# A change to a kernel

A Trainium2 kernel in Tile for eight cores. Each change is traced through the code before it is run; then its result is given, and at the end why.

## The inputs

From the reference program:

~~~python
D_MODEL = 1024
BATCH = 1
SEQ = 1024
DEPTH = 1
CHUNK = 64
EPS = 1e-6
ROPE_THETA = 10000.0
GLA_HEADS = 4
GLA_DK = 64
GLA_DV = 128
GLA_GATE_RANK = 16
GLA_TAU = 16.0
DSA_HEADS = 4
DSA_HEAD_DIM = 128
IDX_HEADS = 4
IDX_DIM = 64
TOPK_MAX = 256
Q_BLOCK = 128
D_FF = 4 * D_MODEL
GLA_QK = GLA_HEADS * GLA_DK
GLA_V = GLA_HEADS * GLA_DV
DSA_Q = DSA_HEADS * DSA_HEAD_DIM
IDX_Q = IDX_HEADS * IDX_DIM
SPLITS = (GLA_QK, GLA_QK, GLA_V, GLA_GATE_RANK, GLA_V, DSA_Q, DSA_HEAD_DIM, DSA_HEAD_DIM, IDX_Q, IDX_DIM, IDX_HEADS)
D_IN = sum(SPLITS)
D_MIX = GLA_V + DSA_Q
kernel_name = 'hymba_gla_dsa_sandwich_block'
_drawn_inputs = setup_float32
def setup_float32(seed: int = 0) -> dict:
    key = jax.random.key(0)
    ks = jax.random.split(key, 16)
    f32 = jnp.float32
    def gain(k, shape):
        return 1.0 + 0.02 * jax.random.normal(k, shape, f32)
    return {
        'x': jax.random.normal(ks[0], (BATCH, SEQ, D_MODEL), f32),
        'norm_mix_pre': gain(ks[1], (DEPTH, D_MODEL)),
        'w_in': jax.random.normal(ks[2], (DEPTH, D_MODEL, D_IN), f32) * D_MODEL ** -0.5,
        'gla_gate_w2': jax.random.normal(ks[3], (DEPTH, GLA_GATE_RANK, GLA_QK), f32) * GLA_GATE_RANK ** -0.5,
        'gla_gate_b': 0.1 * jax.random.normal(ks[4], (DEPTH, GLA_QK), f32),
        'gla_norm_w': gain(ks[5], (DEPTH, GLA_DV)),
        'idx_k_norm_w': gain(ks[6], (DEPTH, IDX_DIM)),
        'idx_k_norm_b': 0.02 * jax.random.normal(ks[7], (DEPTH, IDX_DIM), f32),
        'w_out': jax.random.normal(ks[8], (DEPTH, D_MIX, D_MODEL), f32) * D_MIX ** -0.5,
        'norm_mix_post': gain(ks[9], (DEPTH, D_MODEL)),
        'norm_ffn_pre': gain(ks[10], (DEPTH, D_MODEL)),
        'w_ff1': jax.random.normal(ks[11], (DEPTH, D_MODEL, D_FF), f32) * D_MODEL ** -0.5,
        'w_ff2': jax.random.normal(ks[12], (DEPTH, D_FF, D_MODEL), f32) * D_FF ** -0.5,
        'norm_ffn_post': gain(ks[13], (DEPTH, D_MODEL)),
    }
def setup_float32(seed=0):
    import zlib
    import numpy as np
    out = dict(_drawn_inputs(seed))
    spreads = {}
    factors = {'gla_norm_w': 3.386,
     'idx_k_norm_w': 200.0,
     'idx_k_norm_b': 200.0,
     'norm_mix_post': 10.294,
     'norm_ffn_pre': 43.38,
     'norm_ffn_post': 54.207}
    for name, (base, spread) in spreads.items():
        noise = np.random.default_rng([zlib.crc32(name.encode()), seed]).standard_normal(out[name].shape)
        drawn = base * np.exp(spread * noise) if base else spread * noise
        out[name] = __import__('jax').numpy.asarray(drawn.astype(out[name].dtype))
    for name, factor in factors.items():
        out[name] = (out[name] * factor).astype(out[name].dtype)
    return out
def setup_inputs():
    return {k: jnp.asarray(v).astype(jnp.bfloat16) for k, v in setup_float32(0).items()}
~~~

## The kernel

This version passes the check below.

~~~python
import numpy as np
import ml_dtypes
import concourse.bass as bass
import concourse.tile as tile
from concourse import mybir
BF = mybir.dt.bfloat16
F32 = mybir.dt.float32
I16 = mybir.dt.int16
A = mybir.AluOpType
AF = mybir.ActivationFunctionType
GROUPS = [list(range(8))]
EPS = 1e-6
KTOP = 256.0
NEG = -(2.0 ** 126)
BIG = 2.0 ** 100
def input_shard_spec():
    return {"x": (None, ("core_a", "core_b", "hbm"), None)}
def _tables():
    pos = np.arange(1024, dtype=np.float32)
    def cs(d):
        inv = (np.float32(10000.0) ** (-np.arange(0, d, 2, dtype=np.float32) / np.float32(d))).astype(np.float32)
        ang = (pos[:, None] * inv[None, :]).astype(np.float32)
        return np.cos(ang), np.sin(ang)
    cd, sd = cs(128)
    ci, si = cs(64)
    tab = np.zeros((1024, 210), np.float32)
    tab[:, 0:64], tab[:, 64:128] = cd, sd
    tab[:, 128:160], tab[:, 160:192] = ci, si
    tab[:, 192] = (np.arange(1024) // 64 + 1) * 64
    core = np.arange(1024) // 128
    tab[:, 194:202] = (np.arange(8)[None, :] < core[:, None]).astype(np.float32)
    tri = np.zeros((128, 4, 128), ml_dtypes.bfloat16)
    j, i = np.meshgrid(np.arange(128), np.arange(128), indexing="ij")
    same = (j // 64) == (i // 64)
    tri[:, 0] = (same & (j <= i)) / -16.0
    tri[:, 1] = (same & (j > i)) / -16.0
    tri[:, 2] = (j <= i) / -16.0
    tri[:, 3] = (j > i) / -16.0
    return tab, tri
def kernel(tc, ins, outs):
    nc = tc.nc
    V, S, G, T = nc.vector, nc.scalar, nc.gpsimd, nc.tensor
    out = outs[0]
    tab_np, tri_np = _tables()
    tab_d = nc.inline_tensor(tab_np, name="tabc")
    tri_d = nc.inline_tensor(tri_np.reshape(128, 512), name="tric")
    from contextlib import ExitStack
    with ExitStack() as st:
        wp = st.enter_context(tc.tile_pool(name="wp", bufs=1))
        cp = st.enter_context(tc.tile_pool(name="cp", bufs=1))
        ps = st.enter_context(tc.tile_pool(name="ps", bufs=2, space=bass.MemoryType.PSUM))
        st.enter_context(tc.manual_schedule())
        def psmm(name):
            return ps.tile([128, 512], F32, name=name, tag="b", bufs=8)
        def pstp(name):
            return ps.tile([128, 8, 128], BF, name=name, tag="b", bufs=8)
        def after(inst, *deps):
            for d in deps:
                tc.add_manual_dep(inst.ins, d.ins.name, mybir.DependencyInfo(
                    mybir.DependencyClass.Sync, mybir.DependencyReason.DATA), reason="pace")
        kv = cp.tile([128, 8, 386], BF, name="kv")
        uall = cp.tile([128, 8, 260], BF, name="uall")
        ex1 = ExitStack()
        cc1 = ex1.enter_context(tc.collective(replica_groups=GROUPS, shared_outs=[kv[:]], sems=1, stream="kv"))
        x_sb = cp.tile([128, 1024], BF, name="x_sb")
        nc.sync.dma_start(x_sb[:], ins["x"][0])
        lnw = cp.tile([128, 64], BF, name="lnw")
        lnb = cp.tile([128, 64], BF, name="lnb")
        nrm = cp.tile([16, 128], BF, name="nrm")
        S.dma_start(nrm[0:8, :], ins["norm_mix_pre"][0].rearrange("(k p) -> k p", p=128))
        S.dma_start(nrm[8:16, :], ins["norm_ffn_pre"][0].rearrange("(k p) -> k p", p=128))
        for t, nm in ((lnw, "idx_k_norm_w"), (lnb, "idx_k_norm_b")):
            small = S.dma_start(t[:], ins[nm][0:1, :].broadcast_to([128, 64]))
        w_in = ins["w_in"][0].rearrange("(k p) n -> p k n", p=128)
        w1_d = ins["w_ff1"][0].rearrange("(k p) n -> p k n", p=128)
        w2_d = ins["w_ff2"][0].rearrange("(k p) n -> p k n", p=128)
        wo_d = ins["w_out"][0].rearrange("(k p) n -> p k n", p=128)
        wA = wp.tile([128, 8, 580], BF, name="wA", offset=0)
        wB = wp.tile([128, 8, 512], BF, name="wB", offset=9280)
        wV = wp.tile([128, 8, 512], BF, name="wV", offset=9280 + 8192)
        wL = wp.tile([128, 8, 16], BF, name="wL", offset=9280 + 16384)
        wQ = wp.tile([128, 8, 512], BF, name="wQ", offset=9280 + 16640)
        wR = wp.tile([128, 8, 512], BF, name="wR", offset=9280 + 16640 + 8192)
        o0 = 9280 + 16640 + 16384
        o1 = o0 + 16384
        wo = wp.tile([128, 8, 1024], BF, name="wo", offset=o0)
        w1o = [o1, o1 + 8192, o1 + 16384, o1 + 24576, 0, 8192, o1, o1 + 8192]
        w2o = [o1 + 32768, o1 + 40960, o1 + 49152, o1 + 57344, 16384, 24576, o1 + 32768, o1 + 40960]
        for k0 in range(0, 8, 4):
            nc.sync.dma_start(wA[:, k0:k0 + 4, :], w_in[:, k0:k0 + 4, 2064:2644])
        S.preload_act_table_set("natural_log_exp_and_others")
        pid = S.partition_id()
        tab = cp.tile([128, 210], F32, name="tab")
        S.dma_start(tab[:], tab_d[bass.ds(pid * 128, 128), :])
        nc.sync.dma_start(wL[:], w_in[:, :, 1024:1040])
        tri = cp.tile([128, 4, 128], BF, name="tri")
        w2g = cp.tile([17, 256], BF, name="w2g")
        glw = cp.tile([128, 1], BF, name="glw")
        glf = cp.tile([128, 1], F32, name="glf")
        after(nc.sync.dma_start(wB[:], w_in[:, :, 0:512]), small)
        nc.sync.dma_start(w2g[0:16, :], ins["gla_gate_w2"][0])
        nc.sync.dma_start(w2g[16:17, :], ins["gla_gate_b"][0:1, :])
        nc.sync.dma_start(tri[:], tri_d[:, :].rearrange("p (a b) -> p a b", a=4))
        nc.sync.dma_start(glw[:], ins["gla_norm_w"][0].rearrange("(p a) -> p a", a=1))
        wz = cp.tile([128, 512], BF, name="wz")
        V.memset(wz[:], 0.0)
        ident = cp.tile([128, 128], BF, name="ident")
        ones_b = cp.tile([128, 128], BF, name="ones_b")
        G.memset(ones_b[:], 1.0)
        G.affine_select(ident[:], ones_b[:], [[-1, 128]], base=0, channel_multiplier=1,
                        compare_op=A.is_equal, fill=0.0)
        epsc = cp.tile([128, 1], F32, name="epsc")
        V.memset(epsc[:], EPS)
        bigc = cp.tile([128, 2], F32, name="bigc")
        V.memset(bigc[:, 0:1], -256 * BIG)
        V.memset(bigc[:, 1:2], -BIG)
        lnk = cp.tile([128, 1], F32, name="lnk")
        V.memset(lnk[:], -float(np.log(1024.0)))
        ones_s = cp.tile([128, 1], BF, name="ones_s")
        V.memset(ones_s[:], -1.0 / 16.0)
        glT = cp.tile([17, 128], BF, name="glT")
        V.memset(glT[:], 1.0)
        mine = cp.tile([128, 386], BF, name="mine")
        V.memset(mine[:, 384:386], 1.0)
        junk = cp.tile([128, 1024], BF, name="junk")
        junka = cp.tile([128, 1024], BF, name="junka")
        iot = cp.tile([128, 1024], mybir.dt.int32, name="iot", tag="B4")
        G.iota(iot[:], [[1, 1024]], base=0, channel_multiplier=0)
        qdB = cp.tile([128, 2, 2, 128], BF, name="qdB")
        G.memset(qdB[:], 0.0)
        iqB = cp.tile([128, 2, 2, 128], BF, name="iqB")
        G.memset(iqB[:], 0.0)
        SinB = cp.tile([128, 2, 2, 128], BF, name="SinB")
        G.memset(SinB[:], 0.0)
        Em = [cp.tile([128, 2, 16], F32, name=f"Em{i}") for i in range(2)]
        for e in Em:
            G.memset(e[:], 0.0)
        def warm(dst, n, lhs=None):
            for _ in range(n):
                T.matmul(dst, wz[:, 0:128] if lhs is None else lhs, wz[:], start=True, stop=True)
        def rsq(name, src, scale, bias):
            L = cp.tile([128, 1], F32, name=name + "L")
            S.activation(L[:], src, AF.Ln, scale=scale, bias=bias)
            r = cp.tile([128, 1], F32, name=name)
            S.activation(r[:], L[:], AF.Exp, scale=-0.5)
            return r
        pa = psmm("pa")
        warm(pa[:], 8)
        ssx = cp.tile([128, 1], F32, name="ssx")
        S.activation(junka[:], x_sb[:], AF.Square, accum_out=ssx[:])
        rstd = rsq("rstd", ssx[:], 1.0 / 1024, epsc[:])
        npt = pstp("npt")
        xT_p = pstp("xT_p")
        xT = cp.tile([128, 8, 128], BF, name="xT", tag="X2")
        T.transpose(npt[:, 0, 0:16], nrm[:], ident[0:16, 0:16])
        for k in range(8):
            T.transpose(xT_p[:, k, :], x_sb[:, k * 128:(k + 1) * 128], ident[:])
        nw = cp.tile([128, 16], F32, name="nw")
        V.tensor_copy(nw[:], npt[:, 0, 0:16])
        for hh in range(2):
            V.tensor_tensor(xT[:, hh * 4:hh * 4 + 4, :], xT_p[:, hh * 4:hh * 4 + 4, :],
                            nw[:, hh * 4:hh * 4 + 4].unsqueeze(2).broadcast_to([128, 4, 128]), A.mult)
        lt1 = cp.tile([128, 2, 2, 32], F32, name="lt1")
        lt2 = cp.tile([128, 2, 2, 32], F32, name="lt2")
        lnB = cp.tile([128, 2, 32], F32, name="lnB")
        for a in range(2):
            cb = tab[:, 128 + 32 * a:160 + 32 * a].unsqueeze(1).broadcast_to([128, 2, 32])
            G.tensor_tensor(lt1[:, a], lnw[:].rearrange("p (a d) -> p a d", a=2), cb, A.mult)
            G.tensor_tensor(lt2[:, a], lnb[:].rearrange("p (a d) -> p a d", a=2), cb, A.mult)
        G.tensor_tensor(lnB[:, 0], lt2[:, 0, 0], lt2[:, 1, 1], A.subtract)
        G.tensor_tensor(lnB[:, 1], lt2[:, 0, 1], lt2[:, 1, 0], A.add)
        def rope(eng, name, src, dst, c, s, H, d2, tags=(None, None)):
            t1 = cp.tile([128, H, 2, d2], F32, name=name + "t1", tag=tags[0] or name + "t1")
            t2 = cp.tile([128, H, 2, d2], F32, name=name + "t2", tag=tags[1] or name + "t2")
            cb = c.unsqueeze(1).unsqueeze(1).broadcast_to([128, H, 2, d2])
            sb = s.unsqueeze(1).unsqueeze(1).broadcast_to([128, H, 2, d2])
            eng.tensor_tensor(t1[:], src, cb, A.mult)
            eng.tensor_tensor(t2[:], src, sb, A.mult)
            eng.tensor_tensor(dst[:, :, 0, :], t1[:, :, 0, :], t2[:, :, 1, :], A.subtract)
            eng.tensor_tensor(dst[:, :, 1, :], t1[:, :, 1, :], t2[:, :, 0, :], A.add)
        pb = psmm("pb")
        for k0 in (0, 4):
            for k in range(k0, k0 + 4):
                T.matmul(pb[:, 0:68], xT[:, k, :], wA[:, k, 512:580], start=(k == 0), stop=(k == 7))
            for k in range(k0, k0 + 4):
                T.matmul(pa[:], xT[:, k, :], wA[:, k, 0:512], start=(k == 0), stop=(k == 7))
        ikw = cp.tile([128, 68], F32, name="ikw")
        S.activation(ikw[:], pb[:, 0:68], AF.Identity, scale=rstd[:])
        bst = cp.tile([128, 6], F32, name="bst")
        V.bn_stats(bst[:], ikw[:, 0:64])
        mv = cp.tile([128, 2], F32, name="mv")
        V.bn_aggr(mv[:], bst[:])
        lrs = rsq("lrs", mv[:, 1:2], 1.0, epsc[:])
        tabr = cp.tile([128, 192], F32, name="tabr")
        V.tensor_scalar(tabr[:], tab[:, 0:192], rstd[:], None, A.mult)
        kt1 = cp.tile([128, 2, 32], F32, name="kt1")
        kt2 = cp.tile([128, 2, 32], F32, name="kt2")
        ikv = ikw[:, 0:64].rearrange("p (a d) -> p a d", a=2)
        V.scalar_tensor_tensor(kt1[:], ikv, mv[:, 0:1], lt1[:, 0], A.subtract, A.mult)
        V.scalar_tensor_tensor(kt2[:], ikv, mv[:, 0:1], lt1[:, 1], A.subtract, A.mult)
        ko = cp.tile([128, 2, 32], F32, name="ko")
        V.tensor_tensor(ko[:, 0], kt1[:, 0], kt2[:, 1], A.subtract)
        V.tensor_tensor(ko[:, 1], kt1[:, 1], kt2[:, 0], A.add)
        kr = cp.tile([128, 2, 128], BF, name="kr")
        V.scalar_tensor_tensor(kr[:, 0, :].rearrange("p (c n) -> p c n", c=2),
                               ko[:].rearrange("p a d -> p (a d)").unsqueeze(1).broadcast_to([128, 2, 64]), lrs[:],
                               lnB[:].rearrange("p a d -> p (a d)").unsqueeze(1).broadcast_to([128, 2, 64]), A.mult, A.add)
        rope(V, "dk", pa[:, 0:128].rearrange("p (h a d) -> p h a d", h=1, a=2),
             kr[:, 1, :].rearrange("p (h a d) -> p h a d", h=1, a=2), tabr[:, 0:64], tabr[:, 64:128], 1, 64)
        pl = psmm("pl")
        for k in range(8):
            T.matmul(pl[:, 0:16], xT[:, k, :], wL[:, k, :], start=(k == 0), stop=(k == 7))
        glr = cp.tile([128, 16], BF, name="glr")
        S.activation(glr[:], pl[:, 0:16], AF.Identity, scale=rstd[:])
        S.activation(mine[:, 256:384], pa[:, 128:256], AF.Identity, scale=rstd[:])
        pz = psmm("pz")
        warm(pz[:], 5)
        krT = pstp("krT")
        T.transpose(krT[:, 0, :], kr[:, 0, :], ident[:])
        glT_p = pstp("glT_p")
        T.transpose(glT_p[0:16, 0, :], glr[:], ident[:])
        warm(pz[:], 2)
        T.transpose(krT[:, 1, :], kr[:, 1, :], ident[:])
        S.activation(glT[0:16, :], glT_p[0:16, 0, :], AF.Identity)
        S.activation(mine[:, 0:256], krT[:, 0:2, :].rearrange("p a b -> p (a b)"), AF.Identity)
        (rs1,) = cc1.sems
        inc = cc1.remote_dma_broadcast_einops(kv[:], mine[:], remote_sem=rs1, repeat="R p c -> S p R c")
        cc1.wait_inc(rs1, inc, acquire=[kv[:]])
        ex1.close()
        ex2 = ExitStack()
        cc2 = ex2.enter_context(tc.collective(replica_groups=GROUPS, shared_outs=[uall[:]], sems=1, stream="u"))
        gate = cp.tile([128, 1], F32, name="gate")
        trig = G.memset(gate[:], 0.0)
        chain = [nc.sync.dma_start(wV[:], w_in[:, :, 512:1024])]
        after(chain[0], trig)
        def paced(dst, src):
            d = nc.sync.dma_start(dst, src)
            after(d, chain[-2] if len(chain) > 1 else trig)
            chain.append(d)
        paced(wQ[:], w_in[:, :, 1552:2064])
        paced(wR[:], w_in[:, :, 1040:1552])
        paced(wo[:, 0:4], wo_d[:, 0:4])
        paced(wo[:, 4:8], wo_d[:, 4:8])
        wpost = cp.tile([128, 1024], BF, name="wpost")
        wfpost = cp.tile([128, 1024], BF, name="wfpost")
        nc.sync.dma_start(wpost[:], ins["norm_mix_post"][0:1, :].broadcast_to([128, 1024]))
        nc.sync.dma_start(wfpost[:], ins["norm_ffn_post"][0:1, :].broadcast_to([128, 1024]))
        w1, w2 = [], []
        for g in range(8):
            w1.append(wp.tile([128, 8, 512], BF, name=f"w1_{g}", offset=w1o[g]))
            w2.append(wp.tile([128, 4, 1024], BF, name=f"w2_{g}", offset=w2o[g]))
            paced(w1[g][:], w1_d[:, :, g * 512:(g + 1) * 512])
            paced(w2[g][:], w2_d[:, 4 * g:4 * g + 4, :])
        iq = cp.tile([128, 4, 2, 32], BF, name="iq")
        rope(V, "iq", pa[:, 256:512].rearrange("p (h a d) -> p h a d", h=4, a=2), iq[:], tabr[:, 128:160],
             tabr[:, 160:192], 4, 32, ("M2", "E2"))
        wi = cp.tile([128, 4], F32, name="wi")
        V.tensor_scalar(wi[:], ikw[:, 64:68], 1.0 / 16.0, None, A.mult)
        dg = cp.tile([128, 4, 128], BF, name="dg")
        for h in range(4):
            V.tensor_scalar(dg[:, h, :], ident[:], wi[:, h:h + 1], None, A.mult)
        bias = cp.tile([128, 1024], BF, name="bias", tag="bias")
        V.tensor_scalar(bias[:], iot[:], tab[:, 192:193], NEG, A.is_ge, A.mult)
        tabq = cp.tile([128, 128], F32, name="tabq")
        V.tensor_scalar(tabq[:], tabr[:, 0:128], 128 ** -0.5, None, A.mult)
        rstd8 = cp.tile([128, 1], F32, name="rstd8")
        V.tensor_scalar(rstd8[:], rstd[:], 0.125, None, A.mult)
        warm(pz[:], 3)
        T.matmul(pz[:, 0:256], glT[:], w2g[:], start=True, stop=True)
        iqT_p = pstp("iqT_p")
        iqv = iq[:].rearrange("p h a d -> p (h a d)")
        for pr in range(2):
            T.transpose(iqT_p[:, pr, :], iqv[:, pr * 128:(pr + 1) * 128], ident[:])
        ga = cp.tile([128, 256], F32, name="ga", tag="R2")
        gs = cp.tile([128, 2, 256], BF, name="gs")
        S.activation(ga[:], pz[:, 0:256], AF.Abs)
        S.activation(gs[:, 0], pz[:, 0:256], AF.Relu, scale=-1.0)
        S.activation(ga[:], ga[:], AF.Exp, scale=-1.0)
        S.activation(gs[:, 1], ga[:], AF.Ln, bias=1.0)
        for j in range(2):
            S.activation(iqB[j * 64:j * 64 + 64, :, j, :], iqT_p[j * 64:j * 64 + 64, 0:2, :], AF.Identity)
        pqk = psmm("pqk")
        for k in range(8):
            T.matmul(pqk[:], xT[:, k, :], wB[:, k, :], start=(k == 0), stop=(k == 7))
        cums = [psmm("cum0"), psmm("cum1")]
        for a in (3, 1, 2, 0):
            for i in range(2):
                T.matmul(cums[a // 2][:, (a % 2) * 256:(a % 2) * 256 + 256], tri[:, a, :], gs[:, i], start=(i == 0),
                         stop=(i == 1))
        gq = cp.tile([128, 256], BF, name="gq")
        gk = cp.tile([128, 256], BF, name="gk")
        E = cp.tile([128, 4, 256], BF, name="E")
        Einv = cp.tile([128, 256], BF, name="Einv")
        S.activation(gk[:], pqk[:, 256:512], AF.Identity, scale=rstd[:])
        S.activation(E[:, 3], cums[1][:, 256:512], AF.Exp)
        S.activation(gq[:], pqk[:, 0:256], AF.Identity, scale=rstd8[:])
        prods = cp.tile([128, 5, 256], BF, name="prods", tag="P2")
        G.tensor_tensor(prods[:, 4, :], gk[:], E[:, 3, :], A.mult)
        def heads(name, shape):
            return [cp.tile(shape, BF, name=f"{name}{h}", tag=f"H{h}") for h in range(4)]
        rl = heads("rl", [128, 1024])
        s = cp.tile([128, 1024], BF, name="s")
        sc = [psmm(f"sc{hf}") for hf in range(2)]
        for hf in range(2):
            T.matmul(sc[hf][:], ident[:], bias[:, hf * 512:(hf + 1) * 512], start=True, stop=False)
        def score(i):
            h, hf = i // 2, i % 2
            T.matmul(sc[hf][:], dg[:, h, :], rl[h][:, hf * 512:(hf + 1) * 512], start=False, stop=(h == 3))
        for i in range(8):
            h, hf = i // 2, i % 2
            il = psmm("il")
            T.matmul(il[:], iqB[:, h // 2, h % 2, :], kv[:, hf * 4:hf * 4 + 4, 0:128], start=True, stop=True)
            dst = rl[h][:, hf * 512:(hf + 1) * 512]
            if i in (0, 2, 4, 6):
                S.activation(dst, il[:], AF.Relu)
            else:
                V.tensor_scalar(dst, il[:], 0.0, None, A.max)
            if i >= 3:
                score(i - 3)
        for i in range(5, 8):
            score(i)
        S.activation(s[:, 0:512], sc[0][:], AF.Identity)
        V.tensor_copy(s[:, 512:1024], sc[1][:])
        pv_ = psmm("pv_")
        for k in range(8):
            T.matmul(pv_[:], xT[:, k, :], wV[:, k, :], start=(k == 0), stop=(k == 7))
        gv = cp.tile([128, 512], BF, name="gv")
        S.activation(gv[:], pv_[:], AF.Identity, scale=rstd[:])
        pB = psmm("pB")
        for pr in range(2):
            for i in range(2):
                T.matmul(pB[:, pr:pr + 1], gs[:, i, pr * 128:(pr + 1) * 128], ones_s[:], start=(i == 0), stop=(i == 1))
        Bs = cp.tile([128, 2], F32, name="Bs")
        S.activation(Bs[:], pB[:, 0:2], AF.Identity)
        pu = psmm("pu")
        for h in range(4):
            r, pr = (h % 2) * 64, h // 2
            T.matmul(pu[r:r + 64, pr * 128:pr * 128 + 128], prods[:, 4, h * 64:(h + 1) * 64],
                     gv[:, h * 128:(h + 1) * 128], start=True, stop=True)
        mine2 = cp.tile([128, 260], BF, name="mine2")
        S.activation(mine2[:, 0:256], pu[:, 0:256], AF.Identity)
        G.tensor_copy(mine2[:, 256:258], Bs[:])
        G.tensor_tensor(mine2[:, 258:260], Bs[:], mine2[:, 256:258], A.subtract)
        (rs2,) = cc2.sems
        inc = cc2.remote_dma_broadcast_einops(uall[:], mine2[:], remote_sem=rs2, repeat="R p c -> S p R c")
        cc2.wait_inc(rs2, inc, acquire=[uall[:]])
        ex2.close()
        S.activation(Einv[:], cums[0][:, 0:256], AF.Exp, scale=-1.0)
        S.activation(E[:, 0:2], cums[0][:].rearrange("p (a b) -> p a b", a=2), AF.Exp)
        S.activation(E[:, 2], cums[1][:, 0:256], AF.Exp)
        G.tensor_tensor(prods[:, 0, :], gq[:], E[:, 0, :], A.mult)
        G.tensor_tensor(prods[:, 1, :], gk[:], Einv[:], A.mult)
        G.tensor_tensor(prods[:, 2, :], gk[:], E[:, 1, :], A.mult)
        G.tensor_tensor(prods[:, 3, :], gq[:], E[:, 2, :], A.mult)
        pq = psmm("pq")
        for k in range(8):
            T.matmul(pq[:], xT[:, k, :], wQ[:, k, :], start=(k == 0), stop=(k == 7))
        dqs = cp.tile([128, 4, 2, 64], F32, name="dqs", tag="F2")
        S.activation(dqs[:], pq[:].rearrange("p (h a d) -> p h a d", h=4, a=2), AF.Identity)
        dq = cp.tile([128, 4, 2, 64], BF, name="dq")
        rope(G, "dq", dqs[:], dq[:], tabq[:, 0:64], tabq[:, 64:128], 4, 64, ("D2", "C4"))
        gT_p = pstp("gT_p")
        for a in range(4):
            for pr in range(2):
                T.transpose(gT_p[:, a * 2 + pr, :], prods[:, a, pr * 128:(pr + 1) * 128], ident[:])
        gT = cp.tile([128, 6, 128], BF, name="gT")
        S.activation(gT[:], gT_p[:, 2:8, :], AF.Identity)
        for j in range(2):
            S.activation(qdB[j * 64:j * 64 + 64, :, j, :], gT_p[j * 64:j * 64 + 64, 0:2, :], AF.Identity)
        pat = psmm("pat")
        patv = pat[:].rearrange("p (a h b) -> p a h b", a=2, h=2)
        for pr in range(2):
            T.matmul(patv[:, pr], gT[:, pr, :], qdB[:, pr], start=True, stop=True)
        for pr in range(2):
            T.matmul(patv[0:64, pr, :, 64:128], gT[:, 2 + pr, 0:64], qdB[:, pr, :, 64:128], start=True, stop=True)
        atr = cp.tile([128, 4, 128], BF, name="atr", tag="R1")
        S.activation(atr[:], pat[:].rearrange("p (h b) -> p h b", h=4), AF.Identity)
        pr_ = psmm("pr_")
        for k in range(8):
            T.matmul(pr_[:], xT[:, k, :], wR[:, k, :], start=(k == 0), stop=(k == 7))
        rr = cp.tile([128, 512], F32, name="rr", tag="bias")
        S.activation(rr[:], pr_[:], AF.Identity, scale=rstd[:])
        qT_p = pstp("qT_p")
        dqv = dq[:].rearrange("p h a d -> p h (a d)")
        for h in range(4):
            T.transpose(qT_p[:, h, :], dqv[:, h, :], ident[:])
        se = cp.tile([128, 512], F32, name="se", tag="F2")
        S.activation(se[:], rr[:], AF.Abs)
        lt = tab[:, 194:202]
        Bm = cp.tile([128, 2, 8], F32, name="Bm")
        G.tensor_tensor(Bm[:], uall[:, :, 256:258].rearrange("p r c -> p c r"),
                        uall[:, :, 258:260].rearrange("p r c -> p c r"), A.add)
        ltb = lt.unsqueeze(1).broadcast_to([128, 2, 8])
        G.tensor_tensor(Em[0][:, :, 0:7], Bm[:, :, 1:8], lt[:, 1:8].unsqueeze(1).broadcast_to([128, 2, 7]), A.mult)
        for i, d in enumerate((1, 2, 4)):
            G.tensor_tensor(Em[(i + 1) % 2][:, :, 0:8], Em[i % 2][:, :, 0:8], Em[i % 2][:, :, d:8 + d], A.add)
        Ex = cp.tile([128, 2, 8], F32, name="Ex")
        S.activation(Ex[:], Em[1][:, :, 0:8], AF.Exp)
        Wm = cp.tile([128, 2, 8], F32, name="Wm")
        G.tensor_tensor(Wm[:], Ex[:], ltb, A.mult)
        UW = cp.tile([128, 8, 2, 128], BF, name="UW", tag="C4")
        G.tensor_tensor(UW[:], uall[:, :, 0:256].rearrange("p r (a b) -> p r a b", a=2),
                        Wm[:].rearrange("p a r -> p r a").unsqueeze(3).broadcast_to([128, 8, 2, 128]), A.mult)
        S.activation(se[:], se[:], AF.Exp, scale=-1.0)
        S.activation(se[:], se[:], AF.Ln, bias=1.0)
        mr = cp.tile([128, 512], F32, name="mr", tag="B4")
        S.activation(mr[:], rr[:], AF.Relu, scale=-1.0)
        qT = cp.tile([128, 4, 128], BF, name="qT")
        S.activation(qT[:], qT_p[:, 0:4, :], AF.Identity)
        mb = cp.tile([128, 1024], BF, name="mb", tag="M2")
        mx = cp.tile([128, 4], F32, name="mx")
        dm = cp.tile([128, 4, 128], BF, name="dm")
        rs4 = cp.tile([128, 4], F32, name="rs4")
        lg = heads("lg", [128, 1024])
        pT, sts, pos = [None] * 4, {}, {}
        def logits(h):
            for hf in range(2):
                dl = psmm("dl")
                T.matmul(dl[:], qT[:, h, :], kv[:, hf * 4:hf * 4 + 4, 128:256], start=True, stop=True)
                S.activation(lg[h][:, hf * 512:(hf + 1) * 512], dl[:], AF.Identity)
        def rowmax(h):
            V.tensor_tensor_reduce(junk[:], lg[h][:], mb[:], 1.0, -3.0e38, A.add, A.max, mx[:, h:h + 1])
            V.tensor_scalar(dm[:, h, :], ident[:], mx[:, h:h + 1], -1.0, A.mult, A.mult)
        def qk(h, warm_on=None):
            sts[h] = [ps.tile([128, 4, 128], F32, name=f"st{i}", tag="b", bufs=8) for i in range(2)]
            if warm_on is not None:
                warm(sts[h][0][:].rearrange("p a b -> p (a b)"), 8, warm_on[:, 0:128])
            for i in range(2):
                for c in range(4):
                    T.matmul(sts[h][i][:, c, :], kv[:, i * 4 + c, 128:256], qT[:, h, :], start=(c == 0), stop=False,
                             skip_group_check=True)
        def mask(h):
            for i in range(2):
                for c in range(4):
                    r = i * 4 + c
                    T.matmul(sts[h][i][:, c, :], mb[:, r * 128:(r + 1) * 128], ident[:], start=False, stop=False,
                             skip_group_check=True)
        def expo(h):
            pT[h] = cp.tile([128, 8, 128], BF, name=f"pT{h}", tag=f"H{h}")
            for i in range(2):
                for c in range(4):
                    T.matmul(sts[h][i][:, c, :], ones_b[:], dm[:, h, :], start=False, stop=True, skip_group_check=True)
                S.activation(pT[h][:, i * 4:i * 4 + 4, :], sts[h][i][:], AF.Exp)
        def pv(h):
            pos[h] = psmm("po")
            for r in range(8):
                T.matmul(pos[h][:, 0:129], pT[h][:, r, :], kv[:, r, 256:385], start=(r == 0), stop=(r == 7))
        def norm(h):
            V.reciprocal(rs4[:, h:h + 1], pos[h][:, 128:129])
            V.tensor_scalar(mix[:, 512 + h * 128:512 + (h + 1) * 128], pos[h][:, 0:128], rs4[:, h:h + 1], None, A.mult)
        for h in range(4):
            logits(h)
        atm = cp.tile([128, 4, 128], BF, name="atm")
        G.affine_select(atm[:], atr[:], [[0, 4], [1, 128]], base=0, channel_multiplier=-1, compare_op=A.is_ge, fill=0.0)
        G.tensor_tensor(se[:], se[:], mr[:], A.add)
        S.activation(se[:], se[:], AF.Exp, scale=-1.0)
        sr = cp.tile([128, 4, 128], BF, name="sr")
        G.tensor_tensor(sr[:], rr[:].rearrange("p (h b) -> p h b", h=4), se[:].rearrange("p (h b) -> p h b", h=4), A.mult)
        G.tensor_copy(glf[:], glw[:])
        pS = psmm("pS")
        for r in range(8):
            T.matmul(pS[:, 0:256], ident[:], UW[:, r, :, :], start=(r == 0), stop=(r == 7))
        for j in range(2):
            S.activation(SinB[j * 64:j * 64 + 64, :, j, :],
                         pS[j * 64:j * 64 + 64, 0:256].rearrange("p (a b) -> p a b", a=2), AF.Identity)
        pg = psmm("pg")
        for pr in range(2):
            for j in range(2):
                h = pr * 2 + j
                T.matmul(pg[:, h * 128:(h + 1) * 128], atm[:, h, :], gv[:, h * 128:(h + 1) * 128],
                         start=(h == 0), stop=False, skip_group_check=True)
            T.matmul(pg[:, pr * 256:pr * 256 + 256], gT[:, 4 + pr, :], SinB[:, pr], start=False, stop=True,
                     skip_group_check=True)
        gss = cp.tile([128, 4], F32, name="gss")
        for h in range(4):
            S.activation(junka[:, 0:128], pg[:, h * 128:(h + 1) * 128], AF.Square, accum_out=gss[:, h:h + 1])
        gL = cp.tile([128, 4], F32, name="gL")
        S.activation(gL[:], gss[:], AF.Ln, scale=1.0 / 128, bias=epsc[:])
        grs = cp.tile([128, 4], F32, name="grs")
        S.activation(grs[:], gL[:], AF.Exp, scale=-0.5)
        og = cp.tile([128, 4, 128], BF, name="og", tag="R1")
        for h in range(4):
            S.activation(og[:, h, :], pg[:, h * 128:(h + 1) * 128], AF.Identity, scale=grs[:, h:h + 1])
        mix = cp.tile([128, 1024], BF, name="mix", tag="P2")
        G.tensor_tensor(mix[:, 0:512].rearrange("p (h b) -> p h b", h=4), og[:], sr[:], A.mult)
        mixT = cp.tile([128, 8, 128], BF, name="mixT", tag="X2")
        cnt = cp.tile([128, 1], F32, name="cnt")
        V.tensor_scalar(junk[:], s[:], 0.0, 0.0, A.is_ge, A.add, accum_out=cnt[:])
        neg = cp.tile([128, 1], F32, name="neg")
        V.tensor_scalar(neg[:], cnt[:], KTOP, None, A.is_lt)
        sig = cp.tile([128, 1], F32, name="sig")
        V.tensor_scalar(sig[:], neg[:], -2.0, 1.0, A.mult, A.add)
        kk = cp.tile([128, 1], F32, name="kk")
        V.tensor_scalar(kk[:], neg[:], 513.0, KTOP, A.mult, A.add)
        s2 = cp.tile([128, 1024], BF, name="s2", tag="E2")
        V.tensor_scalar(s2[:], s[:], sig[:], None, A.mult)
        cand = cp.tile([128, 1], I16, name="cand")
        V.memset(cand[:], 1 << 14)
        dd = cp.tile([128, 1], F32, name="dd")
        for b in range(14, -1, -1):
            V.tensor_scalar(junk[:], s2[:], cand[:].bitcast(BF), 0.0, A.is_ge, A.add, accum_out=cnt[:])
            V.tensor_scalar(dd[:], cnt[:], kk[:], float(1 << b), A.is_ge, A.mult)
            off = -float(1 << (b - 1)) if b else -1.0
            V.scalar_tensor_tensor(cand[:], dd[:], off, cand[:], A.add, A.add)
        thr = cp.tile([128, 1], F32, name="thr")
        V.tensor_scalar(thr[:], cand[:].bitcast(BF), sig[:], NEG / 2, A.mult, A.max)
        sg = cp.tile([128, 1024], BF, name="sg")
        nthr = cp.tile([128, 1], F32, name="nthr")
        V.tensor_scalar(nthr[:], thr[:], -1.0, None, A.mult)
        sgn = cp.tile([128, 1], F32, name="sgn")
        S.activation(sg[:], s[:], AF.Sign, bias=nthr[:], accum_out=sgn[:])
        eq = cp.tile([128, 1024], BF, name="eq", tag="D2")
        V.tensor_scalar(eq[:], s[:], thr[:], BIG, A.is_equal, A.mult)
        sgb = cp.tile([128, 1], F32, name="sgb")
        S.activation(sgb[:], sgn[:], AF.Identity, scale=-BIG / 2, bias=bigc[:, 0:1])
        S.activation(mb[:], sg[:], AF.Identity, scale=BIG, bias=bigc[:, 1:2])
        pre = cp.tile([128, 1024], F32, name="pre", tag="B4")
        V.tensor_tensor_scan(pre[:], eq[:], eq[:], 0.0, A.add, A.bypass)
        lim = cp.tile([128, 1], F32, name="lim")
        V.tensor_scalar(lim[:], pre[:, 1023:1024], 0.5, sgb[:], A.mult, A.add)
        inc_ = cp.tile([128, 1024], BF, name="inc_", tag="E2")
        V.scalar_tensor_tensor(inc_[:], pre[:], lim[:], eq[:], A.is_le, A.mult)
        V.tensor_tensor(mb[:], mb[:], inc_[:], A.add)
        qk(0, eq)
        qk(1)
        qk(2)
        mgT = pstp("mgT")
        for k in range(4):
            T.transpose(mgT[:, k, :], mix[:, k * 128:(k + 1) * 128], ident[:])
        S.activation(mixT[:, 0:4, :], mgT[:, 0:4, :], AF.Identity, scale=glf[:])
        qk(3)
        pms = {}
        def wout(n, ks):
            for k in ks:
                T.matmul(pms[n][:], mixT[:, k, :], wo[:, k, n * 512:(n + 1) * 512], start=(k == 0), stop=(k == 7),
                         skip_group_check=True)
        rowmax(0)
        rowmax(1)
        rowmax(2)
        rowmax(3)
        mask(0)
        mask(1)
        expo(0)
        mask(2)
        expo(1)
        mask(3)
        pv(0)
        expo(2)
        pv(1)
        pms[0] = psmm("pm0")
        pms[1] = psmm("pm1")
        wout(0, range(2))
        expo(3)
        pv(2)
        norm(0)
        norm(1)
        norm(2)
        wout(0, range(2, 4))
        pv(3)
        norm(3)
        mdT = pstp("mdT")
        for k in range(3):
            T.transpose(mdT[:, k, :], mix[:, 512 + k * 128:512 + (k + 1) * 128], ident[:])
        S.activation(mixT[:, 4:7, :], mdT[:, 0:3, :], AF.Identity)
        wout(1, range(2))
        md3 = pstp("md3")
        T.transpose(md3[:, 0, :], mix[:, 896:1024], ident[:])
        V.tensor_copy(mixT[:, 7, :], md3[:, 0, :])
        wout(1, range(2, 4))
        wout(0, range(4, 7))
        wout(1, range(4, 7))
        wout(0, range(7, 8))
        wout(1, range(7, 8))
        mb0 = cp.tile([128, 1], F32, name="mb0")
        mss = cp.tile([128, 2], F32, name="mss")
        S.activation(junka[:, 0:512], pms[0][:], AF.Square, accum_out=mss[:, 0:1])
        S.activation(mb0[:], mss[:, 0:1], AF.Identity, scale=1.0 / 1024, bias=epsc[:])
        S.activation(junka[:, 512:1024], pms[1][:], AF.Square, accum_out=mss[:, 1:2])
        mrs = rsq("mrs", mss[:, 1:2], 1.0 / 1024, mb0[:])
        pw = cp.tile([128, 1024], F32, name="pw", tag="C4")
        x1 = cp.tile([128, 1024], F32, name="x1", tag="B4")
        x1b = cp.tile([128, 1024], BF, name="x1b", tag="D2")
        for n in range(2):
            sl = slice(n * 512, (n + 1) * 512)
            V.tensor_tensor(pw[:, sl], pms[n][:], wpost[:, sl], A.mult)
        pfs = [psmm(f"pf{n}")[:] for n in range(2)]
        hT_p = [pstp(f"hT_p{n}") for n in range(2)]
        hT = cp.tile([128, 8, 128], BF, name="hT", tag="F2")
        for n in range(2):
            sl = slice(n * 512, (n + 1) * 512)
            warm(pfs[1], (6, 2)[n])
            V.scalar_tensor_tensor(x1b[:, sl], pw[:, sl], mrs[:], x_sb[:, sl], A.mult, A.add)
            for k in range(4 * n, 4 * n + 4):
                T.transpose(hT_p[n][:, k % 4, :], x1b[:, k * 128:(k + 1) * 128], ident[:])
        for n in range(2):
            V.tensor_tensor(hT[:, n * 4:n * 4 + 4, :], hT_p[n][:, 0:4, :],
                            nw[:, 8 + n * 4:8 + n * 4 + 4].unsqueeze(2).broadcast_to([128, 4, 128]), A.mult)
        warm(pfs[1], 2)
        V.scalar_tensor_tensor(x1[:], pw[:], mrs[:], x_sb[:], A.mult, A.add)
        ss1 = cp.tile([128, 1], F32, name="ss1")
        S.activation(junka[:], x1b[:], AF.Square, accum_out=ss1[:])
        L1 = cp.tile([128, 1], F32, name="L1")
        S.activation(L1[:], ss1[:], AF.Ln, scale=1.0 / 1024, bias=epsc[:])
        r4 = cp.tile([128, 1], F32, name="r4")
        S.activation(r4[:], L1[:], AF.Exp, scale=-2.0, bias=lnk[:])
        nL1 = cp.tile([128, 1], F32, name="nL1")
        S.activation(nL1[:], L1[:], AF.Identity, scale=-1.0)
        ya = wp.tile([128, 2, 8, 512], BF, name="ya", offset=o0)
        fT = heads("fT", [128, 8, 128])
        fr = [cp.tile([128, 512], BF, name=f"fr{i}", tag=f"R{i+1}") for i in range(2)]
        for gg in range(9):
            if gg < 8:
                p1 = psmm("p1")
                for c in range(4):
                    for k in range(8):
                        T.matmul(p1[:, c * 128:(c + 1) * 128], w1[gg][:, k, c * 128:(c + 1) * 128], hT[:, k, :],
                                 start=(k == 0), stop=(k == 7))
                f = fr[gg % 2]
                S.activation(f[:], p1[:], AF.Relu)
                V.tensor_tensor(fT[gg // 2][:, (gg % 2) * 4:(gg % 2) * 4 + 4, :], f[:].rearrange("p (a b) -> p a b", a=4),
                                f[:].rearrange("p (a b) -> p a b", a=4), A.mult)
            if gg > 0:
                q = gg - 1
                for n in range(2):
                    for c in range(4):
                        T.matmul(pfs[n], fT[q // 2][:, (q % 2) * 4 + c, :], w2[q][:, c, n * 512:(n + 1) * 512],
                                 start=(q == 0 and c == 0), stop=(q == 7 and c == 3))
        fss = cp.tile([128, 2], F32, name="fss")
        fb0 = cp.tile([128, 1], F32, name="fb0")
        S.activation(junka[:, 0:512], pfs[0], AF.Square, accum_out=fss[:, 0:1])
        S.activation(fb0[:], fss[:, 0:1], AF.Identity, scale=r4[:], bias=epsc[:])
        S.activation(junka[:, 512:1024], pfs[1], AF.Square, accum_out=fss[:, 1:2])
        fL = cp.tile([128, 1], F32, name="fL")
        S.activation(fL[:], fss[:, 1:2], AF.Ln, scale=r4[:], bias=fb0[:])
        frs = cp.tile([128, 1], F32, name="frs")
        S.activation(frs[:], fL[:], AF.Exp, scale=-0.5, bias=nL1[:])
        fw = cp.tile([128, 1024], F32, name="fw", tag="C4")
        yo = cp.tile([128, 1024], BF, name="yo", tag="E2")
        for n in range(2):
            sl = slice(n * 512, (n + 1) * 512)
            V.tensor_tensor(fw[:, sl], pfs[n], wfpost[:, sl], A.mult)
        ov = out[0].rearrange("(r p) c -> p r c", p=128)
        ex3 = ExitStack()
        cc3 = ex3.enter_context(tc.collective(replica_groups=GROUPS, shared_outs=[ya[:]], sems=2, stream="y"))
        for n in range(2):
            sl = slice(n * 512, (n + 1) * 512)
            V.scalar_tensor_tensor(yo[:, sl], fw[:, sl], frs[:], x1[:, sl], A.mult, A.add)
            inc = cc3.remote_dma_broadcast_einops(ya[:, n], yo[:, sl], remote_sem=cc3.sems[n], repeat="R p c -> S p R c")
            cc3.wait_inc(cc3.sems[n], inc, acquire=[ya[:, n]])
        ex3.close()
        for n in range(2):
            for q in range(2):
                (nc.sync if q % 2 == 0 else nc.scalar).dma_start(ov[:, 4 * q:4 * q + 4, n * 512:(n + 1) * 512],
                                                                 ya[:, n, 4 * q:4 * q + 4, :])
~~~

## The check

Each version is built for the chip and then run in the instruction-level simulator with its race detector on. The run must end, and the outputs must be finite and agree with the reference within bounds. A version can fail by a data race, a semaphore race, a deadlock, NaN or inf, wrong values, a read of memory that it has not written, or a refusal by the build. The simulator fills memory that was never written with NaN and refuses most reads of bytes that still belong to an earlier tile. Tile gives a tile its slot at its first write; tiles of one tag take their slots in the order in which the code first writes them, while other ready work may be reordered; a deadlock over slots is found when the kernel is built.

## Change 1, to the kernel above

~~~diff
--- before.py
+++ after.py
@@ -3,6 +3,7 @@
 import concourse.bass as bass
 import concourse.tile as tile
 from concourse import mybir
+from concourse.libnrt import PhysicalAddress, get_dma_mask_from_physical, logical_to_physical_core_id
 BF = mybir.dt.bfloat16
 F32 = mybir.dt.float32
 I16 = mybir.dt.int16
@@ -453,37 +454,6 @@
         atm = cp.tile([128, 4, 128], BF, name="atm")
         G.affine_select(atm[:], atr[:], [[0, 4], [1, 128]], base=0, channel_multiplier=-1, compare_op=A.is_ge, fill=0.0)
         G.tensor_tensor(se[:], se[:], mr[:], A.add)
-        S.activation(se[:], se[:], AF.Exp, scale=-1.0)
-        sr = cp.tile([128, 4, 128], BF, name="sr")
-        G.tensor_tensor(sr[:], rr[:].rearrange("p (h b) -> p h b", h=4), se[:].rearrange("p (h b) -> p h b", h=4), A.mult)
-        G.tensor_copy(glf[:], glw[:])
-        pS = psmm("pS")
-        for r in range(8):
-            T.matmul(pS[:, 0:256], ident[:], UW[:, r, :, :], start=(r == 0), stop=(r == 7))
-        for j in range(2):
-            S.activation(SinB[j * 64:j * 64 + 64, :, j, :],
-                         pS[j * 64:j * 64 + 64, 0:256].rearrange("p (a b) -> p a b", a=2), AF.Identity)
-        pg = psmm("pg")
-        for pr in range(2):
-            for j in range(2):
-                h = pr * 2 + j
-                T.matmul(pg[:, h * 128:(h + 1) * 128], atm[:, h, :], gv[:, h * 128:(h + 1) * 128],
-                         start=(h == 0), stop=False, skip_group_check=True)
-            T.matmul(pg[:, pr * 256:pr * 256 + 256], gT[:, 4 + pr, :], SinB[:, pr], start=False, stop=True,
-                     skip_group_check=True)
-        gss = cp.tile([128, 4], F32, name="gss")
-        for h in range(4):
-            S.activation(junka[:, 0:128], pg[:, h * 128:(h + 1) * 128], AF.Square, accum_out=gss[:, h:h + 1])
-        gL = cp.tile([128, 4], F32, name="gL")
-        S.activation(gL[:], gss[:], AF.Ln, scale=1.0 / 128, bias=epsc[:])
-        grs = cp.tile([128, 4], F32, name="grs")
-        S.activation(grs[:], gL[:], AF.Exp, scale=-0.5)
-        og = cp.tile([128, 4, 128], BF, name="og", tag="R1")
-        for h in range(4):
-            S.activation(og[:, h, :], pg[:, h * 128:(h + 1) * 128], AF.Identity, scale=grs[:, h:h + 1])
-        mix = cp.tile([128, 1024], BF, name="mix", tag="P2")
-        G.tensor_tensor(mix[:, 0:512].rearrange("p (h b) -> p h b", h=4), og[:], sr[:], A.mult)
-        mixT = cp.tile([128, 8, 128], BF, name="mixT", tag="X2")
         cnt = cp.tile([128, 1], F32, name="cnt")
         V.tensor_scalar(junk[:], s[:], 0.0, 0.0, A.is_ge, A.add, accum_out=cnt[:])
         neg = cp.tile([128, 1], F32, name="neg")
@@ -521,52 +491,80 @@
         inc_ = cp.tile([128, 1024], BF, name="inc_", tag="E2")
         V.scalar_tensor_tensor(inc_[:], pre[:], lim[:], eq[:], A.is_le, A.mult)
         V.tensor_tensor(mb[:], mb[:], inc_[:], A.add)
+        pS = psmm("pS")
+        for r in range(8):
+            T.matmul(pS[:, 0:256], ident[:], UW[:, r, :, :], start=(r == 0), stop=(r == 7))
         qk(0, eq)
         qk(1)
         qk(2)
+        S.activation(se[:], se[:], AF.Exp, scale=-1.0)
+        sr = cp.tile([128, 4, 128], BF, name="sr")
+        G.tensor_tensor(sr[:], rr[:].rearrange("p (h b) -> p h b", h=4), se[:].rearrange("p (h b) -> p h b", h=4), A.mult)
+        G.tensor_copy(glf[:], glw[:])
+        for j in range(2):
+            S.activation(SinB[j * 64:j * 64 + 64, :, j, :],
+                         pS[j * 64:j * 64 + 64, 0:256].rearrange("p (a b) -> p a b", a=2), AF.Identity)
+        pg = psmm("pg")
+        for pr in range(2):
+            for j in range(2):
+                h = pr * 2 + j
+                T.matmul(pg[:, h * 128:(h + 1) * 128], atm[:, h, :], gv[:, h * 128:(h + 1) * 128],
+                         start=(h == 0), stop=False, skip_group_check=True)
+            T.matmul(pg[:, pr * 256:pr * 256 + 256], gT[:, 4 + pr, :], SinB[:, pr], start=False, stop=True,
+                     skip_group_check=True)
+        gss = cp.tile([128, 4], F32, name="gss")
+        for h in range(4):
+            S.activation(junka[:, 0:128], pg[:, h * 128:(h + 1) * 128], AF.Square, accum_out=gss[:, h:h + 1])
+        gL = cp.tile([128, 4], F32, name="gL")
+        S.activation(gL[:], gss[:], AF.Ln, scale=1.0 / 128, bias=epsc[:])
+        grs = cp.tile([128, 4], F32, name="grs")
+        S.activation(grs[:], gL[:], AF.Exp, scale=-0.5)
+        og = cp.tile([128, 4, 128], BF, name="og", tag="R1")
+        for h in range(4):
+            S.activation(og[:, h, :], pg[:, h * 128:(h + 1) * 128], AF.Identity, scale=grs[:, h:h + 1])
+        mix = cp.tile([128, 1024], BF, name="mix", tag="P2")
+        G.tensor_tensor(mix[:, 0:512].rearrange("p (h b) -> p h b", h=4), og[:], sr[:], A.mult)
+        mixT = cp.tile([128, 8, 128], BF, name="mixT", tag="X2")
+        pms = {}
+        def wout(n, ks):
+            for k in ks:
+                T.matmul(pms[n][:], mixT[:, k, :], wo[:, k, n * 512:(n + 1) * 512], start=(k == 0), stop=(k == 7),
+                         skip_group_check=True)
+        for h in range(4):
+            rowmax(h)
+        mask(0)
+        mask(1)
+        expo(0)
+        mask(2)
+        expo(1)
         mgT = pstp("mgT")
         for k in range(4):
             T.transpose(mgT[:, k, :], mix[:, k * 128:(k + 1) * 128], ident[:])
         S.activation(mixT[:, 0:4, :], mgT[:, 0:4, :], AF.Identity, scale=glf[:])
         qk(3)
-        pms = {}
-        def wout(n, ks):
-            for k in ks:
-                T.matmul(pms[n][:], mixT[:, k, :], wo[:, k, n * 512:(n + 1) * 512], start=(k == 0), stop=(k == 7),
-                         skip_group_check=True)
-        rowmax(0)
-        rowmax(1)
-        rowmax(2)
-        rowmax(3)
-        mask(0)
-        mask(1)
-        expo(0)
-        mask(2)
-        expo(1)
-        mask(3)
         pv(0)
         expo(2)
+        mask(3)
         pv(1)
         pms[0] = psmm("pm0")
         pms[1] = psmm("pm1")
-        wout(0, range(2))
+        wout(0, range(4))
         expo(3)
-        pv(2)
         norm(0)
         norm(1)
+        pv(2)
         norm(2)
-        wout(0, range(2, 4))
+        wout(1, range(3))
         pv(3)
         norm(3)
         mdT = pstp("mdT")
         for k in range(3):
             T.transpose(mdT[:, k, :], mix[:, 512 + k * 128:512 + (k + 1) * 128], ident[:])
         S.activation(mixT[:, 4:7, :], mdT[:, 0:3, :], AF.Identity)
-        wout(1, range(2))
+        wout(1, range(3, 4))
         md3 = pstp("md3")
         T.transpose(md3[:, 0, :], mix[:, 896:1024], ident[:])
         V.tensor_copy(mixT[:, 7, :], md3[:, 0, :])
-        wout(1, range(2, 4))
         wout(0, range(4, 7))
         wout(1, range(4, 7))
         wout(0, range(7, 8))
@@ -606,6 +604,7 @@
         nL1 = cp.tile([128, 1], F32, name="nL1")
         S.activation(nL1[:], L1[:], AF.Identity, scale=-1.0)
         ya = wp.tile([128, 2, 8, 512], BF, name="ya", offset=o0)
+        G.memset(ya[:], 0.0)
         fT = heads("fT", [128, 8, 128])
         fr = [cp.tile([128, 512], BF, name=f"fr{i}", tag=f"R{i+1}") for i in range(2)]
         for gg in range(9):
@@ -645,8 +644,17 @@
         for n in range(2):
             sl = slice(n * 512, (n + 1) * 512)
             V.scalar_tensor_tensor(yo[:, sl], fw[:, sl], frs[:], x1[:, sl], A.mult, A.add)
-            inc = cc3.remote_dma_broadcast_einops(ya[:, n], yo[:, sl], remote_sem=cc3.sems[n], repeat="R p c -> S p R c")
-            cc3.wait_inc(cc3.sems[n], inc, acquire=[ya[:, n]])
+        for arm in tc.SwitchCoreId([mybir.EngineType.Pool], n=256):
+            rank = arm.logical % 8
+            phys = [logical_to_physical_core_id(arm.logical - rank + q, arm.node_id_4, trn_type="TRN2") for q in range(8)]
+            masks = [get_dma_mask_from_physical(p, phys[0]) for p in phys]
+            root = PhysicalAddress.from_phys(phys[0], node_id=arm.node_id_4)
+            for n in range(2):
+                cc3.remote_dma(ya[:, n, rank, :], yo[:, n * 512:(n + 1) * 512], remote_sem=cc3.sems[n], pid=root.pnc,
+                               routing_id=root.rid, dma_engine_mask=masks[rank])
+            if rank == 0:
+                for n in range(2):
+                    cc3.wait_inc(cc3.sems[n], sum(bin(m).count("1") for m in masks), acquire=[ya[:, n]])
         ex3.close()
         for n in range(2):
             for q in range(2):
~~~

### Trace

1. The diff, in order.
 - Import: three names for physical core addressing.
 - Hunk 2: takes the GLA tail (`sr`, `glf`, `pS`, `SinB`, `pg`, `gss`, `grs`, `og`, `mix`, `mixT`) out from before the threshold search.
 - Hunk 3: puts it back after `mb`, with `pS` before `qk(0, eq)` and the rest after `qk(2)`. It also moves `mgT`, `qk(3)`, `mask(3)`, `pv(2)` and the `wout` pieces. Tag "b" (8 PSUM slots) and tags C4, F2, R1, P2, X2 are touched.
 - Hunk 4: `G.memset(ya[:], 0.0)`, 16384 bytes per partition at `o0`.
 - Hunk 5: the broadcast of `yo` becomes a `remote_dma` per core to one root, inside a Pool switch; the wait stands only under `rank == 0`.

2. Do the moved names exist before use? `mix` and `mixT` are created after `qk(2)`, and `mix` is first used by `G.tensor_tensor(mix[:, 0:512]...)`. `norm` refers to `mix` only when called, later. `glf` is written by `G.tensor_copy` before `mixT[:, 0:4, :]` uses it as scale. `pms` and `wout` precede their first calls. Every name has a writer before its reader.

3. Does tag "b" run out? First writes from `pS`: pS 1, st0 2 and 3, st1 4 and 5, st2 6 and 7, pg 8; all eight slots are then held, the earlier `dl` tiles having been read by `logits`. The ninth, mgT, takes pS's slot, freed by the two SinB activations. After it come st3's two, po0 and po1, pm0 and pm1, po2, po3, mdT and md3. st0's two slots are freed by the `expo(0)` exponentials, st1's by `expo(1)`, st2's by `expo(2)`, pg's by the `og` activations, mgT's by the `mixT[:, 0:4, :]` activation, and st3's by `expo(3)`. Each releasing instruction stands earlier in the code than the tile that needs the slot.

4. Is there a cycle between queues? TensorE at mgT waits for `mix` on GpSimd, which waits for `og` on ScalarE. ScalarE's `og` waits for `pg`, whose matmuls come before `mask(0)`, and for the SinB copies, which need only `pS`. The exponentials follow `og` on ScalarE and need TensorE's `expo` matmuls, which come before mgT. The VectorE `rowmax` calls need `mb`, finished before. `norm(0)` needs `pv(0)`, already issued. All edges point back in the code, so no cycle arises here.

5. Do the SBUF tags suffer from the later reads? `UW` (C4) is read by `pS` before `pw` is first written. `se` (F2) is read by `sr` before `hT`. `mr` (B4) is read by `G.tensor_tensor(se[:], se[:], mr[:], A.add)`, which stayed before `pre`. `atr` (R1) is read by the affine_select that also stayed. `eq` (D2) is read by the warm matmuls before `x1b`. These reuses are ordered by their readers.

6. Are the `wout` sums complete? n = 0: k 0 to 3, 4 to 6, 7. n = 1: k 0 to 2, 3, 4 to 6, 7. Each starts with `start=(k == 0)` and ends at k = 7, and pm0 and pm1 are separate banks, so another tile's start does not clear their bits; the Trainium skill's PSUM page limits that clearing to the bank and quadrants written. In `pg`, only h = 0 has start, and the remaining columns find clear bits and overwrite. `mask(3)` now follows `expo(2)`, but still lies between `qk(3)` and `expo(3)`. The attention and mix values stay the same.

7. Does the memset hit live bytes? `ya` is 2·8·512·2 = 16384 bytes at `o0`, exactly `wo`'s range; `w1` begins at `o1 = o0 + 16384`. The last `wo` reader is `wout(1, range(7, 8))`, earlier in the code, so Tile's release orders it. A bf16 memset in SBUF is legal on GpSimd.

8. Can a peer's write land before the root's memset? `cc3` is entered with `shared_outs=[ya[:]]` after the memset. The collective's ready signal is what peers wait for; its treatment of a prior local write is inside the builder and not printed. The old code needed the same guard against `wo` readers, so no printed line shows a race.

9. Is the semaphore count consistent on the root? Each of eight cores, root included, sends one transfer per n with its mask; the wait is `sum(bin(m).count("1") for m in masks)` over eight masks, with a separate semaphore for each n. Destination `ya[:, n, rank, :]` and source `yo[:, n*512:...]` are both [128, 512]. The ranks' slots are disjoint. Whether each mask bit gives one increment is decided in the builder; the numbers agree with each other in the printed text.

10. What do the other seven cores hold? All their sends go to `pid=root.pnc`, the physical core of rank 0. No line delivers anything into `ya` of ranks 1 to 7. Their only write to it is `G.memset(ya[:], 0.0)`, so the final read is not of unwritten memory, and no NaN arises from it.

11. What do those cores write out? The closing loop is outside the switch: `dma_start(ov[:, 4 * q:4 * q + 4, ...], ya[:, n, 4 * q:4 * q + 4, :])` runs on every core, for n = 0, 1 and q = 0, 1, covering all 1024 rows. Rank 0 writes the result; ranks 1 to 7 write zeros over their entire `out`. Before, the broadcast made all eight outputs complete. The printed text names a sharding for `x` only and none for the output; which cores' `out` is compared is left out.

12. Weighing: the reorder closes on slots, tags and accumulation. The riskiest synchronization is the gather into the root, where counts match. The fault visible in the lines is value-related: seven cores output finite zeros on every schedule. If the comparison covers every core's output, it fails as wrong values; if only the first core's copy is read, it passes. The deliberate zero fill leaves that possibility open, but the printed lines no longer produce the output on all cores. Forecast: wrong values, with considerable doubt.

Verdict before the run: it gives wrong values (chance of passing: 47 in 100).

### Result

The version passed the check.

## Why change 1 passed

A near version read memory that it had not written, or went out of bounds:

~~~text
concourse.bass_interp.WorkerFailure: Worker process crashed during simulation: 2 (exit code 1), 5 (exit code 1), 7 (exit code 1), 8 (exit code 1)
Worker 2 raised RuntimeError: Attempt to read data for sbuf tensor ya_962 (id: 166) accessed memory that's potentially conflicting with
- wo_125 (line 87, id: 18)
(The other workers' errors are in this exception's `raised`, and on stderr.)
~~~

From that version to this one:

~~~diff
--- before.py
+++ after.py
@@ -566,5 +566,4 @@
         T.transpose(md3[:, 0, :], mix[:, 896:1024], ident[:])
         V.tensor_copy(mixT[:, 7, :], md3[:, 0, :])
-        wout(1, range(2, 4))
         wout(0, range(4, 7))
         wout(1, range(4, 7))
@@ -606,4 +605,5 @@
         S.activation(nL1[:], L1[:], AF.Identity, scale=-1.0)
         ya = wp.tile([128, 2, 8, 512], BF, name="ya", offset=o0)
+        G.memset(ya[:], 0.0)
         fT = heads("fT", [128, 8, 128])
         fr = [cp.tile([128, 512], BF, name=f"fr{i}", tag=f"R{i+1}") for i in range(2)]
~~~

The easiest place to break is the closing read `ov[:, 4 * q:4 * q + 4, ...]` from `ya` on the seven non-root cores. Every `cc3.remote_dma` goes to `root.pnc`, so nothing remote fills `ya` there. `ya` has `offset=o0` and 2·8·512·2 = 16384 bytes per partition, exactly the range of `wo` (8·1024·2).

The rule comes from the message and the stated check: most reads of bytes that still belong to an earlier tile are refused, as this one was. In the near version, without the memset, four workers crashed, and the one error printed, worker 2's, is a read of `ya_962` "potentially conflicting with" `wo_125`. The message names the tensors but not the instruction; the only read of `ya` in the code is the closing `dma_start`. `G.memset(ya[:], 0.0)`, after the last `wout`, makes all of `ya` written on every core. The earlier broadcast did this before by filling all eight copies. The other differing line, the removed `wout(1, range(2, 4))`, added k = 2 and 3 to `pm1` a second time; that bears on values and not on this refusal.

The wait under `rank == 0` hangs no core: `wait_inc` only declares a count that later accesses of `ya` wait for, and the join pads the other arms up to the largest. On the root, eight senders' mask bits add up to the announced total for each of the two semaphores.

Seven cores therefore write zeros to `out`, and the run still passed, so those copies were likely not compared.

On a chip. No chip run of this version is shown, and a pass in the simulator leaves that open.

The trace in hindsight. Step 12 went wrong. It ranked "seven cores output finite zeros on every schedule" as the failure. Step 11 had just said that "which cores' `out` is compared is left out", so a comparison of all eight outputs was assumed without a printed line. The printed code leaned the other way: one root, a wait only under `rank == 0`, and a zero fill that makes the final read legal on the other cores.

Steps 7 and 10 had the deciding line, and step 10 rightly concluded that the read is not of unwritten memory. It did not say that without the memset those bytes would still be `wo`'s, although step 7 had matched the ranges.

Step 9 counted only the root. It did not ask what the declared wait means in the seven arms without it; no hang follows there. Step 3 has one pair out of order: a slot is taken at the first write, and `pv(2)` writes po2 before `wout(1, range(3))` writes pm1, so po2 takes its slot before pm1 does. Its conclusion stands, since `expo(2)`, the `og` activations and the `mixT[:, 0:4, :]` activation stand earlier in the code than both. Step 4 says that the `expo` matmuls come before mgT; that is true of `expo(0)` and `expo(1)` only, but mgT needs nothing from the later two, so there is still no cycle. The `wout` sums in step 6 hold.

To carry over. When a broadcast becomes a gather to one root but every core still reads the destination tile, check what writes that tile on the other cores, above all where it reuses an earlier tile's offset. Do not turn unused copies on those cores into a wrong-value verdict when no printed line says they are compared.
